# A change to a kernel

A Trainium2 kernel in Tile. Each change is traced through the code before it is run; then its result is given, and at the end why.

## The inputs

From the reference program:

~~~python
D_MODEL = 1024
BATCH = 1
SEQ = 1024
DEPTH = 1
DEC_BATCH = 1
DEC_SEQ = 1024
PAST_LEN = 128
BRANCH_W = D_MODEL // 2
N_BRANCH = 4
CONV_W = 4
NORM_EPS = 1e-6
LRU_W = BRANCH_W
LRU_BLOCKS = 4
LRU_BLOCK_W = LRU_W // LRU_BLOCKS
LRU_C = 8.0
GLA_HEADS = 4
GLA_DK = BRANCH_W // 2 // GLA_HEADS
GLA_DV = BRANCH_W // GLA_HEADS
GLA_RANK = 16
GLA_TAU = 16.0
GLA_CHUNK = 64
DN_HEADS = 4
DN_DK = BRANCH_W // DN_HEADS
DN_DV = BRANCH_W // DN_HEADS
DN_CHUNK = 64
S5_GROUP_W = 16
S5_GROUPS = BRANCH_W // S5_GROUP_W
S5_STATE = 64
IN_WIDTHS = (
    LRU_W, LRU_W,
    GLA_HEADS * GLA_DK, GLA_HEADS * GLA_DK, GLA_HEADS * GLA_DV, BRANCH_W, 2 * GLA_RANK,
    3 * BRANCH_W, BRANCH_W, 4 * DN_HEADS,
    BRANCH_W, BRANCH_W,
)
D_IN = sum(IN_WIDTHS)
kernel_name = 'hybrid_bidir_rglru_gla_gdn_s5'
_first_inputs = setup_inputs
_narrow_inputs = setup_inputs
~~~

The reference program's inputs, by name, type and shape:

~~~text
x_prompt: float32 [1, 1024, 1024]
x_sample: float32 [1, 1024, 1024]
norm_g: float32 [1, 1024]
w_in: float32 [1, 1024, 5680]
lru_conv_w: float32 [1, 4, 512]
lru_conv_b: float32 [1, 512]
lru_w_a: float32 [1, 2, 4, 128, 128]
lru_b_a: float32 [1, 2, 512]
lru_w_x: float32 [1, 2, 4, 128, 128]
lru_b_x: float32 [1, 2, 512]
lru_lambda: float32 [1, 2, 512]
gla_w_up: float32 [1, 2, 16, 256]
gla_b_up: float32 [1, 2, 256]
gla_norm_g: float32 [1, 128]
dn_conv_w: float32 [1, 4, 1536]
dn_a_log: float32 [1, 2, 4]
dn_dt_bias: float32 [1, 2, 4]
dn_norm_g: float32 [1, 128]
s5_lambda_re: float32 [1, 2, 32, 64]
s5_lambda_im: float32 [1, 2, 32, 64]
s5_log_dt: float32 [1, 2, 32]
s5_b_re: float32 [1, 2, 32, 64, 16]
s5_b_im: float32 [1, 2, 32, 64, 16]
s5_c_re: float32 [1, 2, 32, 16, 64]
s5_c_im: float32 [1, 2, 32, 16, 64]
s5_d: float32 [1, 512]
s5_w_glu: float32 [1, 512, 512]
s5_b_glu: float32 [1, 512]
w_branch: float32 [1, 4, 512, 1024]
w_merge_gate: float32 [1, 4, 1024, 1024]
b_merge_gate: float32 [1, 4, 1024]
w_out: float32 [1, 1024, 1024]
final_norm_g: float32 [1024]
~~~

## The kernel

This version passes the check below. Parts that the changes do not touch are left out, as marked.

~~~python
from contextlib import ExitStack
import concourse.bass as bass
import concourse.tile as tile
from concourse import mybir
from concourse._compat import with_exitstack
F32 = mybir.dt.float32
F32R = mybir.dt.float32r
I32 = mybir.dt.int32
AF = mybir.ActivationFunctionType
ALU = mybir.AluOpType
AX = mybir.AxisListType
PSUM = bass.MemoryType.PSUM
DRAM = bass.MemoryType.DRAM
D = 1024
T = 1024
W = 512
NT = T // 128
EPS = 1e-6
BIG = 1e30
LRU_X, LRU_G = 0, 512
GLA_Q, GLA_K, GLA_V, GLA_G, GLA_LR = 1024, 1280, 1536, 2048, 2560
DN_QKV, DN_G, DN_BA = 2592, 4128, 4640
S5_U, S5_G = 4656, 5168
# ... lines 24 to 29 stand in the diff
    def pool(name, bufs=1, space=None, stack=ctx, side=None):
        kw = {} if space is None else {"space": space}
        if side:
# ... lines 33 to 46 stand in the diff
                    self.at = (line[0], i)
# ... lines 48 to 55 stand in the diff
    ps = {}
    def banks(stack, **nb):
        ps["pool"] = pool(nm("psp"), 1, PSUM, stack)
        ps["nb"] = nb
    def bank(tag):
        return ps["pool"].tile([128, 512], F32, tag=tag, bufs=ps["nb"][tag], name=nm(tag))
    def weave(*gens):
        live = [[(x[2:] or (0.0,))[0], (1.0 - (x[2:] or (0.0,))[0]) / x[0], x[1]] for x in gens]
# ... lines 64 to 72 stand in the diff
                          reason="program order")
    def mm(*a, **kw):
        PE.matmul(*a, **kw)
    def transpose(*a):
        PE.transpose(*a)
    def act(out, in_, func, **kw):
        return S.activation(out=out, in_=in_, func=func, **kw)
    def tt(eng, out, a, b, op):
        eng.tensor_tensor(out, a, b, op)
    def ts(eng, out, a, s1, s2, o1, o2=None):
        if o2 is None:
            eng.tensor_scalar(out, a, s1, None, o1)
        else:
            eng.tensor_scalar(out, a, s1, s2, o1, o2)
    def stt(out, a, s, b, o1, o2):
        V.scalar_tensor_tensor(out, a, s, b, o1, o2)
# ... lines 89 to 91 left out
    HALVES = (slice(0, 512), slice(512, 1024))
    def nm(p):
        cnt[0] += 1
        return f"{p}{cnt[0]}"
# ... lines 96 to 144 left out
        for _ in range(3):
# ... lines 146 to 151 left out
        return tc.high_priority(offset=n)
    def split_tile(pl, size, srcs, n, tag="w", rb=2, hb=2, to=None):
        raw = pl.tile([128, size], F32, tag=tag + "raw", bufs=rb, name=nm("raw"))
        if to:
            hi, lo = to
# ... lines 157 to 166 stand in the diff
        per = min(kt, size // m)
        out = []
        for q in range(0, kt, per):
            def srcs(raw, q=q):
                yield (raw[:, :per * m].rearrange("p (k c) -> p k c", k=per),
                       src[(k0 + q) * 128:(k0 + q + per) * 128, c0:c0 + m].rearrange("(k p) c -> p k c", p=128))
            hi, lo = split_tile(pl, size, srcs, per * m, "w", rb, hb)
            for k in range(per):
                out.append((hi[:, k * m:(k + 1) * m], lo[:, k * m:(k + 1) * m]))
# ... lines 176 to 185 stand in the diff
    def mm3(out, ws, xs):
        run(mm3_steps(out, ws, xs))
    def put_y(y, s, n, b):
        dma(ysp[s, n, b * 128:(b + 1) * 128], y)
    w_in = A["w_in"][0]
# ... lines 191 to 197 left out
    qkv_d = dr.tile([8, 4, 128, T], F32, name="qkv_d")
    gat_d = dr.tile([8, 128, T], F32, name="gat_d")
# ... lines 200 to 206 left out
    def make_xn(s, st, bufs=1):
        xp = pool(f"xp{s}", bufs, stack=st)
        ss = xp.tile([128, NT], F32, name=f"ss{s}")
        xn = [xnp.tile([128, 2, T], F32R, tag=f"xn{k}", name=f"xn{s}_{k}") for k in range(8)]
        def gen():
            for g in range(2):
# ... lines 213 to 219 left out
                ms = xp.tile([128, 4], F32, tag="ms", name=nm("ms"))
# ... lines 221 to 224 left out
                for k in range(8):
# ... lines 226 to 229 left out
                    act(xn[k][:, 0, c], p, AF.Copy, scale=norm_g[:, k:k + 1])
                    stt(xn[k][:, 1, c], p, norm_g[:, k:k + 1], xn[k][:, 0, c].bitcast(F32),
                        ALU.mult, ALU.subtract)
# ... lines 233 to 252 stand in the diff
                    mm(p[:, :256], a, b, start=(n == 0), stop=(n == 23))
                    n += 1
            with soon():
                evac(i, p[:, :256])
    def gate_steps(xn, wp, c0, out):
        def evac(hf, sl, p):
# ... lines 259 to 279 stand in the diff
        raw = pl_.tile([128, size], F32, tag="wraw", bufs=rb, name=nm("raw"))
        v = raw.rearrange("p (k c) -> p k c", k=8)
        for c0, n, col0 in ((0, 32, GLA_LR), (32, 16, DN_BA), (48, 16, DN_BA)):
# ... lines 283 to 291 left out
        for sl in HALVES:
            p = bank("pj")
            for k, w in enumerate(ws):
                if k:
                    mm(p[:48], w[:, 0:48], xn[k][:, 1, sl], start=False, stop=False)
                mm(p[:112], w, xn[k][:, 0, sl], start=(k == 0), stop=(k == 7))
                if k == 0:
                    mm(p[:48], w[:, 0:48], xn[k][:, 1, sl], start=False, stop=False)
# ... lines 300 to 306 stand in the diff
        pv = p[:, 0:384].rearrange("p (c x) -> p c x", c=8)
        z = pl.tile([128, 2, 2, 4, 8], F32, name=f"z{s}")
# ... lines 309 to 317 left out
        act(e, e, AF.Exp, scale=-1.0)
        lp = log1p_acc(pl, e, [128, 128], "z")
        lnb = pl.tile([128, 64], F32, name=f"lnb{s}")
        stt(lnb, zf[:, 0:64], 0.0, lp[:, 0:64], ALU.min, ALU.subtract)
# ... lines 322 to 327 stand in the diff
        gd = gf.rearrange("p (d x) -> p d x", d=2)
        ts(V, g[:, :, 0], gd, 196608.0, None, ALU.add)
        ts(V, g[:, :, 0], g[:, :, 0], 196608.0, None, ALU.subtract)
# ... lines 331 to 336 stand in the diff
        mm(pg[:, 64:128], t_lo, f2(g[:, 1]), start=True, stop=True)
        mm(pg[:, 128:256], ones, g.rearrange("p d x y -> p (d x y)"), start=True, stop=True)
        GG = pl.tile([128, 2, 2, 2, 32], F32, name=f"GG{s}")
        V.tensor_copy(GG.rearrange("p a d x y -> p (a d x y)"), pg[:, 0:256])
# ... lines 341 to 403 stand in the diff
            p = bank("cr")
            for c in range(4):
                transpose(p[:, c * 128:(c + 1) * 128], qs[:, g, c * 128:(c + 1) * 128], ident)
            i = act(LN[:, 0, g * 16:(g + 1) * 16].rearrange("p (r c) -> p r c", c=4),
                    p.rearrange("p (c r x) -> p r c x", c=4, x=32)[:, :, :, 0], AF.Ln, bias=eps_t)
        act(LN[:, 1], LN[:, 1], AF.Ln, bias=eps_t)
        last_ln[:] = [i]
    def dn_rows(s, pr, LN, pl):
        wt = lambda shape, tag: pl.tile(shape, F32, tag=tag, name=nm(tag))
# ... lines 413 to 450 left out
        pr.update(scl=scl, sch=sch, ex=ex)
# ... lines 452 to 455 left out
        wt = lambda shape, tag, bufs=None: pl.tile(shape, F32, tag=tag, name=nm(tag), bufs=bufs)
        slab = lambda: pl.tile([128, T], F32, tag="sl", bufs=8, name=nm("sl"))
# ... lines 458 to 519 left out
        of = lambda t_, b: t_[b * 64:b * 64 + 64, 0:256].rearrange("p (q x) -> p q x", q=4)
# ... lines 521 to 588 left out
        wt = lambda shape, tag, bufs=None: pl.tile(shape, F32, tag=tag, name=nm(tag), bufs=bufs)
        slab = lambda: pl.tile([128, T], F32, tag="sl", bufs=9, name=nm("sl"))
# ... lines 591 to 596 left out
        at, qd = [], []
# ... lines 598 to 615 left out
        for g4 in range(2):
# ... lines 617 to 625 left out
        X = []
# ... lines 627 to 684 left out
    def norm_out(pl, tag, ots, ng, sg, dst, sq, on, wait=1, wait2=0):
        wt = lambda shape, tag: pl.tile(shape, F32, tag=tag, name=nm(tag))
# ... lines 687 to 700 left out
        for g4 in range(2):
            p = bank(tag)
            for c in range(4):
                transpose(p[:, c * 128:(c + 1) * 128], on3[:, g4 * 4 + c], ident)
            sl = slice(g4 * 512, (g4 + 1) * 512)
            stt(y[:, sl], p, ng[:, 0:1], sg[:, sl], ALU.mult, ALU.mult)
# ... lines 707 to 788 stand in the diff
            for hf in range(2):
                sl = slice(hf * 512, (hf + 1) * 512)
                p = bank("gl")
# ... lines 792 to 821 left out
            for g4 in range(2):
                p = bank("gl")
                for c in range(4):
# ... lines 825 to 831 stand in the diff
                p = bank("gl")
# ... lines 833 to 841 left out
            for i in range(1, NT - 1):
                c = i if d == 0 else 7 - i
                cn = c + 1 if d == 0 else c - 1
                stt(Smd[:, cn], Smd[:, c], sm[:, 1, c:c + 1], Smd[:, cn], ALU.mult, ALU.add)
# ... lines 846 to 858 stand in the diff
            pz = [bank("gl").rearrange("p (c d n) -> p c d n", c=2, d=2) for h in range(2)]
            for j in range(2):
                cs = slice((c2 + j) * 128, (c2 + j + 1) * 128)
# ... lines 862 to 865 left out
            for h in range(2):
                sc = wt([128, 2, 128], f"sc{h}")
# ... lines 868 to 873 stand in the diff
                cs = slice(c * 128, (c + 1) * 128)
                o = slice(j * 128, (j + 1) * 128)
                use = [d for d in range(2) if (c > 0 if d == 0 else c < 7)]
                for n, d in enumerate(use):
                    for h in range(2):
                        mm(po[h][:, o], qd[d][hp[h], cs], Sm[d][hp[h], c], start=(n == 0), stop=False)
                for h in range(2):
# ... lines 881 to 887 stand in the diff
            for e in ends:
                run(e) if _ else next(e)
# ... lines 890 to 894 left out
    def cmul(ore, oim, are, aim, bre, bim, ta, tb, eng=V):
# ... lines 896 to 902 left out
    def s5_rot(rot, pl):
        for qd in range(NQ):
            gs = slice(qd * 4, qd * 4 + 4)
            E = pl.tile([128, 3, 4, 128], F32, tag="E", name=nm("E"))
            V.memset(E[:, 0, :, 0:1], 1.0)
            V.memset(E[:, 1, :, 0:1], 0.0)
            for lv in range(7):
                m = 1 << lv
                b0, b1 = bc(rot[:, 0, lv, gs], m), bc(rot[:, 1, lv, gs], m)
                e0, e1 = E[:, 0, :, 0:m], E[:, 1, :, 0:m]
                f0, f1 = E[:, 0, :, m:2 * m], E[:, 1, :, m:2 * m]
                tv = pl.tile([128, 4, 64], F32, tag="tm", name=nm("tm"))[:, :, 0:m]
                tv2 = pl.tile([128, 4, 64], F32, tag="tm2", name=nm("tm2"))[:, :, 0:m]
                if lv == 0:
                    for ri in range(2):
                        V.tensor_copy(E[:, ri, :, 1:2], rot[:, ri, 0, gs].unsqueeze(2))
                    continue
                tt(V, f0, e0, b0, ALU.mult)
                tt(V, tv, e1, b1, ALU.mult)
                tt(V, f0, f0, tv, ALU.subtract)
                tt(G, f1, e0, b1, ALU.mult)
                tt(G, tv2, e1, b0, ALU.mult)
                tt(G, f1, f1, tv2, ALU.add)
            G.tensor_copy(E[:, 2], bc(rot[:, 0, 7, gs], 128))
            G.memset(E[0:64, 2, :, 0:1], 0.0)
            G.memset(E[64:128, 2, :, 127:128], 0.0)
            yield
            dma(rot_d[qd], E)
    def s5_setup(pl, rot):
# ... lines 932 to 935 left out
        lre, lim = t32(), t32()
# ... lines 937 to 942 stand in the diff
        ldt = t32()
        for d in range(2):
            dma(ldt[d * 64:(d + 1) * 64], A["s5_log_dt"][0, d].partition_broadcast(64))
# ... lines 946 to 967 left out
        act(cs, r, AF.Sin, scale=0.5)
# ... lines 969 to 978 left out
        are, aim = pw[:, 0, 1], pw[:, 1, 1]
# ... lines 980 to 1000 left out
        for _ in range(3):
# ... lines 1002 to 1006 left out
        with ExitStack() as st:
# ... lines 1008 to 1018 left out
            cc = ep.tile([128, 2, 32, 16], F32, name="s5cc")
            for i, nme in enumerate(("s5_c_re", "s5_c_im")):
                p = bank("st")
                for b in range(4):
# ... lines 1023 to 1028 stand in the diff
            for ri in range(2):
                for t_ in range(8):
                    V.tensor_copy(pwo[0:64, 0, ri, :, t_], pw[0:64, ri, 7 - t_])
# ... lines 1032 to 1038 left out
            for qd in range(NQ):
                gs = slice(qd * 4, qd * 4 + 4)
                prod = {}
                for io, src in ((0, bb), (1, cc)):
# ... lines 1043 to 1057 left out
                    tt(eng, M[:, :, 1], M[:, :, 1], tq4, ALU.add)
                    if io == 1:
                        ts(eng, M[:, :, 1], M[:, :, 1], -1.0, None, ALU.mult)
# ... lines 1061 to 1066 stand in the diff
                    for g in range(4):
                        transpose(p[:, g * 128:(g + 1) * 128],
# ... lines 1069 to 1071 left out
                for ri in range(2):
                    V.tensor_copy(CA[0:64, ri, :, 8:15], Mo[0:64, :, ri, 0:7])
# ... lines 1074 to 1079 stand in the diff
                        mm(p[g * 32:g * 32 + 16, 0:240], bb[:, ri, qd * 4 + g],
                           CA[:, ri, g].rearrange("p l i -> p (l i)"), start=(ri == 0), stop=(ri == 1))
# ... lines 1082 to 1089 left out
    def s5_core(s, xn, wp, pl):
        wt = lambda shape, tag, bufs=None: pl.tile(shape, F32, tag=tag, name=nm(tag), bufs=bufs)
        def u_block(b):
# ... lines 1093 to 1109 stand in the diff
                for g in range(4):
                    mm(p[:, g * 128:(g + 1) * 128], tin[:, g, ri], uT[:, g], start=True, stop=True)
                pz.append(p.rearrange("p (g n) -> p g n", g=4))
            return uT, E, pz
        def scan(qd, uT, E, pz):
# ... lines 1115 to 1144 left out
        def tail(qd, uT, tk, tout, s0, s1):
# ... lines 1146 to 1153 left out
            act(zt[0][:, qd % 2 * 4:qd % 2 * 4 + 4], p.rearrange("p (g c) -> p g c", g=4), AF.Gelu_apprx_tanh)
            if qd % 2 == 1:
# ... lines 1156 to 1173 stand in the diff
                sg = fp.tile([128, 512], F32, tag=tag, bufs=2, name=nm("fg"))
                act(sg, p, AF.Sigmoid, bias=bmg[:, n, m:m + 1])
                dma(gs_d[s, n, m, :, sl], sg)
            yield from proj_steps(xn, wp, A["w_merge_gate"][0, n], m * 128, 128, ev)
            done.add((s, n, m))
# ... lines 1179 to 1205 left out
    def beside(gen, n, other):
        for i, _ in enumerate(gen):
            if i % n == n - 1:
                next(other, None)
            yield
        run(other)
# ... lines 1212 to 1215 left out
                sg = yp.tile([128, 512], F32, tag="sg", bufs=2, name=nm("sg"))
# ... lines 1217 to 1238 left out
                sg = yp.tile([128, 512], F32, tag="sg", bufs=2, name=nm("sg"))
# ... lines 1240 to 1243 left out
                    sg = yp.tile([128, 512], F32, tag="sg", bufs=2, name=nm("sg"))
# ... lines 1245 to 1266 left out
        for hf, sl in enumerate(HALVES):
# ... lines 1268 to 1318 left out
                        def srcs(raw, k=k, cs=cs):
                            yield raw, A["w_out"][0, k * 128:(k + 1) * 128, cs]
# ... lines 1321 to 1326 left out
            if not tail:
                finish(0, 4)
# ... lines 1329 to 1342 stand in the diff
    wp = (pool("wp"), 512, 2, 4)
    ident = cp.tile([128, 128], F32, name="ident")
    G.memset(ident, 0.0)
    G.affine_select(out=ident, in_=ident, pattern=[[-1, 128]], compare_op=ALU.not_equal,
                    fill=1.0, base=0, channel_multiplier=1)
    norm_g = col(A["norm_g"][0], 8, "norm_g")
    with ExitStack() as st:
        banks(st, cr=8)
        xn, g = make_xn(0, st, 2)
        weave((2, g))
    def last_part(s, mg, me):
        xn = None
# ... lines 1355 to 1362 left out
    for s in range(nseq):
        if s:
            xn = last_part(s - 1, mg, me)
        with ExitStack() as br:
            fp = pool(f"fg{s}", 1, stack=br)
            bp = pool(f"bp{s}", 1, stack=br)
            with ExitStack() as st:
# ... lines 1370 to 1372 left out
                if s == 0:
                    with ExitStack() as st2:
                        sp = pool("small", 1, stack=st2)
                        ones = cp.tile([128, 128], F32, name="ones")
# ... lines 1377 to 1399 left out
                        dn_cw = cp.tile([128, 12, 4], F32, name="dn_cw")
# ... lines 1401 to 1406 left out
                        lru_cw = cp.tile([128, 4, 4], F32, name="lru_cw")
# ... lines 1408 to 1423 left out
                        sp8 = cp.tile([128, 8], F32, name="sp8")
# ... lines 1425 to 1433 left out
                        sp8n = cp.tile([128, 8], F32, name="sp8n")
                        ts(V, sp8n, sp8, -1.0, None, ALU.mult)
                        gla_bn = cp.tile([128, 2, 2], F32, name="gla_bn")
                        ts(V, gla_bn, gla_bu, -1.0, None, ALU.mult)
# ... lines 1438 to 1471 stand in the diff
        with ExitStack() as st:
            banks(st, pj=3, cr=1, r0=1, r1=1, ot=2)
            yp = pool(f"my{s}", 1, stack=st)
            with ExitStack() as s2:
                cpl = pool(f"dr{s}", 1, stack=s2)
                cor = chain(*(dn_core2(s, h, xn, pr, cpl) for h in range(4)))
                later = [(2, m) for m in range(7, 0, -1)]
                parts = []
                branch = lambda n: load_split(lambda b: ysp[s, n, b * 128:(b + 1) * 128], yp)
                for x, e, n in zip((3, 1, 1, 1), (6, 2, 2, 2), (None, 0, 1, 3)):
                    blk, later = later[:x], later[x:]
                    ys, ld = load_split(lambda b: z_d[s, b], yp) if n is None else branch(n)
# ... lines 1484 to 1487 left out
                steps = 96 + 96 + 3 * 64 + 16 * sum((s, n, m) not in done for n in (0, 1, 3) for m in range(8))
                each = 110
# ... lines 1490 to 1496 stand in the diff
        'lru_w_x', 'lru_b_x', 'lru_lambda', 'gla_w_up', 'gla_b_up', 'gla_norm_g', 'dn_conv_w',
# ... lines 1498 to 1519 left out
~~~

## The check

Each version is built for the chip and then run in the instruction-level simulator with its race detector on. The run must end, and the outputs must be finite and agree with the reference within bounds. A version can fail by a data race, a semaphore race, a deadlock, NaN or inf, wrong values, a read of memory that it has not written, or a refusal by the build. The simulator fills memory that was never written with NaN and refuses most reads of bytes that still belong to an earlier tile. Tile gives a tile its slot at its first write; tiles of one tag take their slots in the order in which the code first writes them, while other ready work may be reordered; a deadlock over slots is found when the kernel is built.

## Change 1, to the kernel above

~~~diff
--- before.py
+++ after.py
@@ -24,6 +24,96 @@
 G5 = 32
 TC = 8
 NQ = 8
+class Clock:
+    NEUTRAL = ("Copy", "Square", "Abs", "Relu", "Identity")
+    def __init__(self):
+        self.t = dict.fromkeys("PVSGD", 0.0)
+        self.ready, self.used, self.birth, self.slots, self.stored = {}, {}, {}, {}, {}
+        self.acc, self.behind, self.func = 0.0, 0, None
+    def new(self, key, bufs, name):
+        q = self.slots.setdefault(key, [])
+        if len(q) >= bufs:
+            self.birth[name] = self.used.get(q[-bufs], 0.0)
+        q.append(name)
+    @staticmethod
+    def free(ap):
+        n = 1
+        for _, k in ap.ap[1:]:
+            n *= k
+        return n
+    @staticmethod
+    def region(ap):
+        lo = hi = ap.offset
+        for st, k in ap.ap:
+            lo, hi = lo + min(0, st * (k - 1)), hi + max(0, st * (k - 1))
+        return lo, hi
+    def cost(self, eng, what, out, ins, kw):
+        n = max([self.free(x) for x in ins] + [self.free(out)])
+        if eng == "P":
+            n = self.free(ins[-1])
+            if what == "transpose":
+                return 109.0
+            if ins[0].dtype == F32R:
+                return n / 2.4 + 13.6
+            return 2 * max(n / 1.2 + 4, self.free(ins[0]) / 1.2 + 4)
+        if eng == "V":
+            if "scan" in what:
+                return 300 + 2.25 * n
+            return 90 + 1.15 * n
+        if eng == "G":
+            return 320 + 2.1 * n if what == "tensor_tensor" else 150 + n
+        f = kw.get("func")
+        f = getattr(f, "name", str(f)) if f is not None else "Copy"
+        table = 0.0
+        if f not in self.NEUTRAL and f != self.func:
+            self.func, table = f, 1280.0
+        return 200 + 0.84 * n + table
+    def op(self, eng, what, a, kw):
+        aps = [x for x in a if hasattr(x, "tensor")] + [x for k, x in kw.items() if k != "out" and hasattr(x, "tensor")]
+        out = kw["out"] if "out" in kw else aps.pop(0)
+        now, name = self.t["P"], out.tensor.name
+        r = max(self.birth.get(name, 0.0), self.ready.get(name, 0.0))
+        for x in aps:
+            r = max(r, self.ready.get(x.tensor.name, 0.0))
+        dur = self.cost(eng, what, out, aps, kw)
+        if eng == "P":
+            start = max(now, r)
+            self.t["P"] = start + dur
+            done = start + dur + 230
+        else:
+            done = max(r, self.t[eng], now) + dur + 130
+            self.t[eng] = max(self.t[eng], now) + dur
+        self.note(name, aps, done)
+    def note(self, name, aps, done):
+        if self.behind:
+            done = self.t["P"]
+        self.ready[name] = max(self.ready.get(name, 0.0), done)
+        for x in (name, *(x.tensor.name for x in aps)):
+            self.used[x] = max(self.used.get(x, 0.0), done)
+        if not self.behind:
+            self.acc = max(self.acc, done)
+    def move(self, out, src):
+        now = self.t["P"]
+        r = max(now, self.birth.get(out.tensor.name, 0.0))
+        if src.space == DRAM:
+            lo, hi = self.region(src)
+            for l2, h2, t in self.stored.get(src.tensor.name, ()):
+                if l2 <= hi and lo <= h2:
+                    r = max(r, t)
+        else:
+            r = max(r, self.ready.get(src.tensor.name, 0.0))
+        n = 4.0
+        for _, k in out.ap:
+            n *= k
+        done = max(r, self.t["D"]) + 2300 + n / 180
+        self.t["D"] = max(self.t["D"], now) + n / 180
+        if out.space == DRAM:
+            self.stored.setdefault(out.tensor.name, []).append((*self.region(out), done))
+            self.used[src.tensor.name] = max(self.used.get(src.tensor.name, 0.0), done)
+        else:
+            self.note(out.tensor.name, (), done)
+class At(float):
+    pass
 @with_exitstack
 def tile_hybrid_trunk(ctx: ExitStack, tc: tile.TileContext, A):
     nc = tc.nc
@@ -33,14 +123,23 @@
             kw["side"] = side
         if space is not DRAM:
             kw["reuse_waits"] = "tile"
-        return stack.enter_context(tc.tile_pool(name=name, bufs=bufs, **kw))
+        return Pool(stack.enter_context(tc.tile_pool(name=name, bufs=bufs, **kw)), bufs)
+    clk = Clock()
+    class Pool:
+        def __init__(self, p, bufs):
+            self.p, self.bufs = p, bufs
+        def tile(self, *a, **kw):
+            t = self.p.tile(*a, **kw)
+            clk.new((id(self), kw.get("tag") or kw.get("name")), kw.get("bufs") or self.bufs, t.tensor.name)
+            return t
     class Line:
-        def __init__(self, eng, on=True):
-            self.eng, self.on, self.at = eng, on, None
+        def __init__(self, eng, key, on=True):
+            self.eng, self.key, self.on, self.at = eng, key, on, None
         def __getattr__(self, name):
             f = getattr(self.eng, name)
             def call(*a, **kw):
                 i = f(*a, **kw)
+                clk.op(self.key, name, a, kw)
                 if line[0] and self.on:
                     if self.at and self.at[0] == line[0]:
                         after(i, self.at[1])
@@ -48,8 +147,10 @@
                 return i
             return call
     line = [0]
-    V, S, G, PE = Line(nc.vector, False), Line(nc.scalar, False), Line(nc.gpsimd, False), Line(nc.tensor)
-    dma = nc.sync.dma_start
+    V, S, G, PE = Line(nc.vector, "V", False), Line(nc.scalar, "S", False), Line(nc.gpsimd, "G", False), Line(nc.tensor, "P")
+    def dma(out, src):
+        clk.move(out, src)
+        return nc.sync.dma_start(out, src)
     cp = pool("const")
     dr = pool("dram", space=DRAM)
     xnp = pool("xnp")
@@ -64,9 +165,48 @@
         while live:
             e = min(live, key=lambda x: x[0])
             try:
-                e[0] += e[1] * (next(e[2]) or 1.0)
+                x = next(e[2])
+                e[0] += e[1] * (x if isinstance(x, (int, float)) and x and not isinstance(x, At) else 1.0)
             except StopIteration:
                 live.remove(e)
+    class Chain:
+        def __init__(self, gen):
+            self.gen, self.at, self.acc, self.dense, self.live = gen, 0.0, 0.0, False, True
+        def when(self):
+            return self.at() if callable(self.at) else self.at
+        def step(self):
+            clk.acc = 0.0
+            try:
+                x = next(self.gen)
+            except StopIteration:
+                self.live, x = False, "E"
+            self.acc = max(self.acc, clk.acc)
+            self.dense = x == "D"
+            if not self.dense:
+                self.at = x if isinstance(x, At) or callable(x) else self.acc
+                self.acc = 0.0
+    def mesh(chains, fill=None):
+        line[0] = nm("l")
+        chains, fill, holder = [Chain(g) for g in chains], fill and Chain(fill), None
+        while live := [x for x in chains if x.live]:
+            now = clk.t["P"]
+            small = [x for x in live if not x.dense and (w := x.when()) is not None and w <= now]
+            x = small[0] if small else holder
+            if x is None:
+                dense = [x for x in live if x.dense] or ([fill] if fill and fill.live else [])
+                if dense:
+                    x = dense[0]
+                else:
+                    x = min((x for x in live if x.when() is not None), key=lambda x: x.when())
+            x.step()
+            if x.dense:
+                holder = x
+            elif holder is x:
+                holder = None
+        while fill and holder is fill:
+            fill.step()
+            holder = fill if fill.dense else None
+        line[0] = 0
     def after(i, j):
         tc.add_manual_dep(i.ins, j.ins.name,
                           mybir.DependencyInfo(mybir.DependencyClass.NoSync, mybir.DependencyReason.DATA),
@@ -157,10 +297,12 @@
         else:
             hi = pl.tile([128, size], F32R, tag=tag + "hi", bufs=hb, name=nm("hi"))
             lo = pl.tile([128, size], F32R, tag=tag + "lo", bufs=hb, name=nm("lo"))
+        clk.behind += 1
         for view, src in srcs(raw):
             dma(view, src)
         S.copy(hi[:, :n], raw[:, :n])
         tt(G, lo[:, :n], raw[:, :n], hi[:, :n].bitcast(F32), ALU.subtract)
+        clk.behind -= 1
         return hi, lo
     def wcols(wp, src, k0, kt, c0, m):
         pl, size, rb, hb = wp
@@ -176,10 +318,10 @@
         return out
     def mm3_steps(out, ws, xs):
         for k, (wh, wl) in enumerate(ws):
+            yield "D"
             xh, xl = xs(k)
             for n, (a, b) in enumerate(((wh, xh), (wh, xl), (wl, xh))):
                 mm(out, a, b, start=(k == 0 and n == 0), stop=(k == len(ws) - 1 and n == 2))
-            yield
     def run(gen):
         for _ in gen:
             pass
@@ -233,20 +375,22 @@
                 yield
         return xn, gen()
     def proj_steps(xn, wp, src, c0, m, evac, tag="pj"):
+        yield "D"
         ws = wcols(wp, src, 0, 8, c0, m)
         for hf, sl in enumerate(HALVES):
             p = bank(tag)
             yield from mm3_steps(p[:m], ws, lambda k: (xn[k][:, 0, sl], xn[k][:, 1, sl]))
             with soon():
                 evac(hf, sl, p[:m])
-    def proj_cm(*a):
-        run(proj_steps(*a))
     def proj_tok(xn, wp, src, c0, toks, evac):
+        yield "D"
         ws = wcols(wp, src, 0, 8, c0, 256)
         for i, tsl in enumerate(toks):
             p = bank("pj")
             n = 0
             for k in range(8):
+                if k % 2 == 0:
+                    yield "D"
                 wh, wl = ws[k]
                 xh, xl = xn[k][:, 0, tsl], xn[k][:, 1, tsl]
                 for a, b in ((xh, wh), (xh, wl), (xl, wh)):
@@ -259,21 +403,20 @@
             act(out[:, sl], p, AF.Sigmoid)
             tt(V, out[:, sl], out[:, sl], p, ALU.mult)
         yield from proj_steps(xn, wp, w_in, c0, 128, evac)
-    def gate_block(*a):
-        run(gate_steps(*a))
     def conv_in(xn, wp, up, c0):
         V.memset(up[:, 0:2], 0.0)
         V.memset(up[:, T + 2:T + 3], 0.0)
         def evac(hf, sl, p):
             S.copy(up[:, 2 + hf * 512:2 + (hf + 1) * 512], p)
-        proj_cm(xn, wp, w_in, c0, 128, evac)
+        yield from proj_steps(xn, wp, w_in, c0, 128, evac)
     def conv(out, up, cw, bias=None):
+        n = out.shape[1]
         if bias is None:
-            ts(V, out, up[:, 0:T], cw[:, 0:1], None, ALU.mult)
+            ts(V, out, up[:, 0:n], cw[:, 0:1], None, ALU.mult)
         else:
-            ts(V, out, up[:, 0:T], cw[:, 0:1], bias, ALU.mult, ALU.add)
+            ts(V, out, up[:, 0:n], cw[:, 0:1], bias, ALU.mult, ALU.add)
         for j in range(1, 4):
-            stt(out, up[:, j:j + T], cw[:, j:j + 1], out, ALU.mult, ALU.add)
+            stt(out, up[:, j:j + n], cw[:, j:j + 1], out, ALU.mult, ALU.add)
     def misc(s, xn, wp, pl):
         t = pl.tile([48, T], F32, name=f"misc{s}")
         pl_, size, rb, hb = wp
@@ -300,7 +443,7 @@
             S.copy(t[:, sl], p[64:112])
             tt(V, t[:, sl], t[:, sl], p[:48], ALU.add)
         return t
-    def dn_prep(s, ms, pl):
+    def dn_prep(s, ms, pr, pl):
         p = bank("cr")
         for c in range(NT):
             transpose(p[:, c * 48:(c + 1) * 48], ms[:, c * 128:(c + 1) * 128], ident[0:48, 0:48])
@@ -322,6 +465,7 @@
         g = pl.tile([128, 2, 2, 32], F32, name=f"g{s}")
         gf = pl.tile([128, 64], F32, name=f"gf{s}")
         stt(gf, zf[:, 64:128], 0.0, lp[:, 64:128], ALU.max, ALU.add)
+        yield
         gv = gf.rearrange("p (x c) -> p x c", c=8)
         tt(V, gv, gv, bc(dn_ea, 8), ALU.mult)
         ts(V, gf, gf, -1.0, -256.0, ALU.mult, ALU.max)
@@ -331,6 +475,7 @@
         tt(V, g[:, :, 1], gd, g[:, :, 0], ALU.subtract)
         beta = cp.tile([128, 64], F32, tag="beta", name=f"beta{s}")
         act(beta, lnb, AF.Exp)
+        yield
         pg = bank("cr")
         f2 = lambda a: a.rearrange("p x y -> p (x y)")
         mm(pg[:, 0:64], t_up, f2(g[:, 0]), start=True, stop=True)
@@ -341,63 +486,66 @@
         dec = cp.tile([128, 2, 32], F32, tag="dec", name=f"dec{s}")
         tt(V, dec, GG[:, 1, :, 0], GG[:, 1, :, 1], ALU.add)
         act(dec, dec, AF.Exp)
-        return dict(G=GG, lnb=lnb.rearrange("p (d x) -> p d x", d=2), beta=beta, dec=dec.rearrange("p d x -> p (d x)"))
-    def dn_proj(s, xn, wp, pl, LN, rows, pr, ms, tp):
+        pr.update(G=GG, lnb=lnb.rearrange("p (d x) -> p d x", d=2), beta=beta, dec=dec.rearrange("p d x -> p (d x)"))
+    def dn_proj(s, xn, wp, pl, LN, pr, tp):
         wt = lambda shape, tag, bufs=2: pl.tile(shape, F32, tag=tag, name=nm(tag), bufs=bufs)
-        def first(h, i):
-            up = wt([128, T + 4], "dup")
-            conv_in(xn, wp, up, DN_QKV + i * 512 + h * 128)
-            cv = wt([128, T], "dcv")
-            conv(cv, up, dn_cw[:, i * 4 + h])
-            sg = wt([128, T], "dsg")
-            act(sg, cv, AF.Sigmoid)
-            tt(G, cv, cv, sg, ALU.mult)
-            return cv, sg
-        def second(h, i, cv, sg):
-            u = s * 4 + h
-            if i < 2:
-                dma(qkv_d[u, i], cv)
-            if i == 0:
-                act(sg, cv, AF.Square)
-                p = bank("sm")
-                rows = [slice(32 * (h % 2 * 2 + hf), 32 * (h % 2 * 2 + hf) + 1) for hf in range(2)]
-                for r, sl in zip(rows, HALVES):
-                    mm(p[r], ones[:, 0:1], sg[:, sl], start=True, stop=True)
-                for r in rows:
-                    S.copy(qs[r, h // 2], p[r])
-            if i >= 1:
-                dst = wt([128, 8, 128], "dtk")
-                for g4 in range(2):
-                    p = bank("cr")
-                    for c in range(4):
-                        cc = g4 * 4 + c
-                        transpose(p[:, c * 128:(c + 1) * 128], cv[:, cc * 128:(cc + 1) * 128], ident)
-                    S.copy(dst[:, g4 * 4:g4 * 4 + 4], p.rearrange("p (c n) -> p c n", c=4))
-                dma(qkv_d[u, 1 + i].rearrange("p (c n) -> p c n", c=8), dst)
-                if i == 1:
-                    act(sg, dst.rearrange("p c n -> p (c n)"), AF.Square)
-                    V.tensor_reduce(LN[:, 1, h * 8:h * 8 + 8], sg.rearrange("p (c n) -> p c n", c=8), AX.X, ALU.add)
+        made = []
+        def first():
+            for h in range(4):
+                for i in range(3):
+                    if len(made) > 1:
+                        yield lambda: 0.0 if len(made) < 2 else None
+                    up = wt([128, T + 4], "dup")
+                    yield from conv_in(xn, wp, up, DN_QKV + i * 512 + h * 128)
+                    cv = wt([128, T], "dcv")
+                    conv(cv, up, dn_cw[:, i * 4 + h])
+                    sg = wt([128, T], "dsg")
+                    act(sg, cv, AF.Sigmoid)
+                    clk.acc = 0.0
+                    tt(G, cv, cv, sg, ALU.mult)
+                    made.append((h, i, cv, sg, clk.acc))
+                gt = wt([128, T], "dgt", 1)
+                yield from gate_steps(xn, wp, DN_G + h * 128, gt)
+                dma(gat_d[s * 4 + h], gt)
+        def second():
+            for _ in range(12):
+                yield lambda: made[0][4] if made else None
+                h, i, cv, sg, _ = made[0]
+                u = s * 4 + h
+                if i < 2:
+                    dma(qkv_d[u, i], cv)
+                if i == 0:
+                    act(sg, cv, AF.Square)
+                    yield
+                    p = bank("sm")
+                    rows = [slice(32 * (h % 2 * 2 + hf), 32 * (h % 2 * 2 + hf) + 1) for hf in range(2)]
+                    for r, sl in zip(rows, HALVES):
+                        mm(p[r], ones[:, 0:1], sg[:, sl], start=True, stop=True)
+                    for r in rows:
+                        S.copy(qs[r, h // 2], p[r])
+                if i >= 1:
+                    dst = wt([128, 8, 128], "dtk")
+                    for g4 in range(2):
+                        p = bank("cr")
+                        for c in range(4):
+                            cc = g4 * 4 + c
+                            transpose(p[:, c * 128:(c + 1) * 128], cv[:, cc * 128:(cc + 1) * 128], ident)
+                        S.copy(dst[:, g4 * 4:g4 * 4 + 4], p.rearrange("p (c n) -> p c n", c=4))
+                    dma(qkv_d[u, 1 + i].rearrange("p (c n) -> p c n", c=8), dst)
+                    if i == 1:
+                        act(sg, dst.rearrange("p c n -> p (c n)"), AF.Square)
+                        V.tensor_reduce(LN[:, 1, h * 8:h * 8 + 8], sg.rearrange("p (c n) -> p c n", c=8), AX.X, ALU.add)
+                made.pop(0)
+                if (h, i) == (3, 1):
+                    yield
+                    dn_norms(qs, LN)
+                    rows_ = dn_rows(s, pr, LN, tp)
+                    next(rows_)
+                    yield
+                    run(rows_)
         qs = pl.tile([128, 2, 512], F32, name=nm("qs"))
         G.memset(qs, 0.0)
-        pend = None
-        for h in range(4):
-            for i in range(4):
-                if (h, i) == (0, 1):
-                    pr.update(dn_prep(s, ms, tp))
-                if i < 3:
-                    new = (h, i) + first(h, i)
-                else:
-                    new = None
-                    if h == 3:
-                        dn_norms(qs, LN)
-                        next(rows)
-                    gt = wt([128, T], "dtk")
-                    gate_block(xn, wp, DN_G + h * 128, gt)
-                    dma(gat_d[s * 4 + h], gt)
-                if pend:
-                    second(*pend)
-                pend = new
-                yield
+        return second(), first()
     last_ln = []
     def dn_norms(qs, LN):
         for g in range(2):
@@ -707,82 +855,79 @@
             if wait2 and g4 == 0:
                 yield wait2
         put_y(y, *dst)
-    def lru_block(s, b, xn, wp, pl):
-        two = ("r", "i", "sg")
+    def lru_all(s, xn, wp, pl):
+        two = ("r", "i")
         wt = lambda shape, tag, dt=F32: pl.tile(shape, dt, tag=tag, name=nm(tag), bufs=2 if tag in two else 1)
-        up = wt([128, T + 4], "up")
-        conv_in(xn, wp, up, LRU_X + b * 128)
-        yield
-        xc = wt([128, T], "xc")
-        conv(xc, up, lru_cw[:, b], lru_cb[:, b:b + 1])
-        xh, xl = wt([128, T], "xh", F32R), wt([128, T], "xl", F32R)
-        S.copy(xh, xc)
-        tt(G, xl, xc, xh.bitcast(F32), ALU.subtract)
-        def srcs(raw):
-            v = raw[:, :512].rearrange("p (a d c) -> p a d c", a=2, d=2)
-            yield v[:, 0], A["lru_w_a"][0, :, b].rearrange("d i j -> i d j")
-            yield v[:, 1], A["lru_w_x"][0, :, b].rearrange("d i j -> i d j")
-        hi, lo = split_tile(pl, 512, srcs, 512, "lw", 1, 1)
-        sg = wt([128, T], "sg")
-        gate = gate_steps(xn, wp, LRU_G + b * 128, sg)
-        def half():
-            for _ in range(8):
-                next(gate, None)
-        half()
-        yield 0.4
-        hv = []
-        for d in range(2):
-            gts = []
-            for gi, bias in ((0, lru_ba), (1, lru_bx)):
-                r = wt([128, T], ("r", "i")[gi])
-                mi = slice((gi * 2 + d) * 128, (gi * 2 + d + 1) * 128)
-                for hf in range(2):
-                    sl = slice(hf * 512, (hf + 1) * 512)
-                    p = bank("lr")
-                    for n, (a, x) in enumerate(((hi, xh), (hi, xl), (lo, xh))):
-                        mm(p, a[:, mi], x[:, sl], start=(n == 0), stop=(n == 2))
-                    act(r[:, sl], p, AF.Sigmoid, bias=bias[:, d, b:b + 1])
-                gts.append(r)
-                if gi == 0:
-                    if d == 0:
-                        half()
-                        run(gate)
-                    yield 0.4
-            r, ig = gts
-            j = d * 4 + b
-            tt(G, ig, ig, xc, ALU.mult)
-            a = wt([128, T], "a")
-            act(a, r, AF.Exp, scale=sp8n[:, j:j + 1])
-            act(r, r, AF.Tanh, scale=sp8[:, j:j + 1])
-            a2 = wt([128, T + 4], "up")[:, 0:T]
-            act(a2, a, AF.Square)
-            stt(r, a2, 1.0, r, ALU.add, ALU.mult)
-            act(r, r, AF.Sqrt)
-            tt(V, ig, ig, r, ALU.mult)
-            if d == 0:
-                V.tensor_tensor_scan(ig, a, ig, 0.0, ALU.mult, ALU.add)
-            else:
-                V.tensor_tensor_scan(ig[:, ::-1], a[:, ::-1], ig[:, ::-1], 0.0, ALU.mult, ALU.add)
-            hv.append(ig)
+        def front(b):
+            up = wt([128, T + 4], "up")
+            yield from conv_in(xn, wp, up, LRU_X + b * 128)
+            xc = wt([128, T], "xc")
+            xh, xl = wt([128, T], "xh", F32R), wt([128, T], "xl", F32R)
+            cb = lru_cb[:, b:b + 1]
+            for sl in HALVES:
+                conv(xc[:, sl], up[:, sl.start:sl.stop + 3], lru_cw[:, b], cb)
+                S.copy(xh[:, sl], xc[:, sl])
+                tt(G, xl[:, sl], xc[:, sl], xh[:, sl].bitcast(F32), ALU.subtract)
+            def srcs(raw):
+                v = raw[:, :512].rearrange("p (a d c) -> p a d c", a=2, d=2)
+                yield v[:, 0], A["lru_w_a"][0, :, b].rearrange("d i j -> i d j")
+                yield v[:, 1], A["lru_w_x"][0, :, b].rearrange("d i j -> i d j")
+            hi, lo = split_tile(pl, 512, srcs, 512, "lw", 1, 1)
+            return xc, xh, xl, hi, lo
+        def products(b, xc, xh, xl, hi, lo):
+            r, ig = ([wt([128, T], t_) for _ in range(2)] for t_ in two)
+            for d in range(2):
+                for gi, (dst, bias) in enumerate(((r[d], lru_ba), (ig[d], lru_bx))):
+                    mi = slice((gi * 2 + d) * 128, (gi * 2 + d + 1) * 128)
+                    for sl in HALVES:
+                        p = bank("lr")
+                        for n, (a, x) in enumerate(((hi, xh), (hi, xl), (lo, xh))):
+                            mm(p, a[:, mi], x[:, sl], start=(n == 0), stop=(n == 2))
+                        act(dst[:, sl], p, AF.Sigmoid, bias=bias[:, d, b:b + 1])
+                    yield At(0.0)
+                tt(G, ig[d], ig[d], xc, ALU.mult)
+            return r, ig
+        def scans(b, r, ig):
+            sg = wt([128, T], "sg")
+            gate = gate_steps(xn, wp, LRU_G + b * 128, sg)
+            for d in range(2):
+                j = d * 4 + b
+                a = wt([128, T], "a")
+                act(a, r[d], AF.Exp, scale=sp8n[:, j:j + 1])
+                act(r[d], r[d], AF.Tanh, scale=sp8[:, j:j + 1])
+                a2 = wt([128, T], "a2")
+                act(a2, a, AF.Square)
+                stt(r[d], a2, 1.0, r[d], ALU.add, ALU.mult)
+                act(r[d], r[d], AF.Sqrt)
+                tt(V, ig[d], ig[d], r[d], ALU.mult)
+                h = ig[d]
+                if d == 0:
+                    V.tensor_tensor_scan(h, a, h, 0.0, ALU.mult, ALU.add)
+                else:
+                    V.tensor_tensor_scan(h[:, ::-1], a[:, ::-1], h[:, ::-1], 0.0, ALU.mult, ALU.add)
+            yield from gate
+            tt(G, ig[0], ig[0], ig[1], ALU.add)
+            tt(V, sg, ig[0], sg, ALU.mult)
+            put_y(sg, s, 0, b)
+        new = yield from front(0)
+        for b in range(4):
             yield
-        tt(G, hv[0], hv[0], hv[1], ALU.add)
-        tt(V, sg, hv[0], sg, ALU.mult)
-        put_y(sg, s, 0, b)
-        yield 0.01
+            got = yield from products(b, *new)
+            if b < 3:
+                new = yield from front(b + 1)
+            yield from scans(b, *got)
     def gla_pair(s, pr, xn, ms, wp, pl):
         wt = lambda shape, tag, dt=F32: pl.tile(shape, dt, tag=tag, name=nm(tag))
         q, k = wt([128, T], "q"), wt([128, T], "k")
         for t_, c0 in ((q, GLA_Q), (k, GLA_K)):
             def ev(hf, sl, p, t_=t_):
                 S.copy(t_[:, sl], p)
-            proj_cm(xn, wp, w_in, c0 + pr * 128, 128, ev)
-            yield
+            yield from proj_steps(xn, wp, w_in, c0 + pr * 128, 128, ev)
         vt = wt([128, 8, 256], "vt")
         def evv(i, p):
             V.tensor_copy(vt[:, i], p)
-        proj_tok(xn, wp, w_in, GLA_V + pr * 256,
-                 [slice(c * 128, (c + 1) * 128) for c in range(NT)], evv)
-        yield
+        yield from proj_tok(xn, wp, w_in, GLA_V + pr * 256,
+                            [slice(c * 128, (c + 1) * 128) for c in range(NT)], evv)
         qd, ki, Sm = [], [], []
         for d in range(2):
             Ab, Rl = wt([128, T], "Ab"), wt([128, T], "Rl")
@@ -825,7 +970,7 @@
                     cc = g4 * 4 + c
                     transpose(p[:, c * 128:(c + 1) * 128], k_[:, cc * 128:(cc + 1) * 128], ident)
                 S.copy(kT[:, g4 * 4:g4 * 4 + 4], p.rearrange("p (c n) -> p c n", c=4))
-            yield 0.3
+            yield
             Smd = wt([128, 8, 128], f"Sm{d}")
             own = (slice(0, 4), slice(4, 7)) if d == 0 else (slice(4, 8), slice(1, 4))
             for cg in own:
@@ -846,13 +991,14 @@
             use_c = slice(1, 8) if d == 0 else slice(0, 7)
             tt(V, Smd[:, use_c], Smd[:, use_c], bc(sm[:, 0, use_c], 128), ALU.mult)
             Sm.append(Smd)
-            yield
+            if d == 0:
+                yield At(0.0)
         sgs = []
         for h in range(2):
             sg = wt([128, T], "qk"[h])
-            gate_block(xn, wp, GLA_G + (pr * 2 + h) * 128, sg)
+            yield from gate_steps(xn, wp, GLA_G + (pr * 2 + h) * 128, sg)
             sgs.append(sg)
-            yield
+        yield
         ot = [wt([128, 8, 128], "kT"), wt([128, 8, 128], "Rl")]
         hp = [slice(0, 64), slice(64, 128)]
         for c2 in range(0, NT, 2):
@@ -868,6 +1014,7 @@
                 tt(V, sc, pz[h][:, :, 1], dmul.unsqueeze(1).to_broadcast([128, 2, 128]), ALU.mult)
                 V.copy_predicated(sc, m_su.unsqueeze(1).to_broadcast([128, 2, 128]), pz[h][:, :, 0])
                 scs.append(sc)
+            yield
             po = [bank("gl") for h in range(2)]
             for j in range(2):
                 c = c2 + j
@@ -881,7 +1028,8 @@
                     mm(po[h][:, o], scs[h][:, j], vt[:, c, h * 128:(h + 1) * 128], start=False, stop=True)
             for h in range(2):
                 S.copy(ot[h][:, c2:c2 + 2], po[h][:, 0:256].rearrange("p (c n) -> p c n", c=2))
-            yield
+            yield At(0.0)
+        yield
         ends = [norm_out(pl, "gl", [ot[h]], gla_ng, sgs[h], (s, 1, pr * 2 + h), wt([128, T], ("Ab", "qd0")[h]),
                          ot[h].rearrange("p c n -> p (c n)")) for h in range(2)]
         for _ in range(2):
@@ -937,6 +1085,7 @@
         for src, dst in ((A["s5_lambda_re"], lre), (A["s5_lambda_im"], lim)):
             ld = pl.tile([32, 2, 64], F32, tag="lld", name=nm("lld"))
             dma(ld, src[0].rearrange("d g p -> g d p"))
+            yield
             p = bank("st")
             transpose(p[:, 0:32], ld.rearrange("g d p -> g (d p)"), ident[0:32, 0:32])
             V.tensor_copy(dst, p[:, 0:32])
@@ -1023,6 +1172,7 @@
                     ld = ep.tile([128, 2, 64], F32, tag="cld", name=nm("cld"))
                     for d in range(2):
                         dma(ld[:, d], A[nme][0, d, b * 8:(b + 1) * 8].rearrange("g i p -> (g i) p"))
+                    yield
                     transpose(p[:, b * 128:(b + 1) * 128], ld.rearrange("x d p -> x (d p)"), ident)
                 V.tensor_copy(cc[:, i].rearrange("p g i -> p (g i)"), p)
             pwo = ep.tile([128, 2, 2, 32, 8], F32, name="s5pwo")
@@ -1061,6 +1211,7 @@
                     prod[io] = M
                 Mi, Mo = prod[0], prod[1]
                 dma(tout_d[qd], Mo.rearrange("p g r t i -> p g r (t i)"))
+                yield
                 Ti = ep.tile([128, 4, 2, 128], F32, tag="Ti", name=nm("Ti"))
                 for ri in range(2):
                     p = bank("st")
@@ -1074,6 +1225,7 @@
                     V.tensor_copy(CA[64:128, ri, :, 0:7], Mo[64:128, :, ri, 1:8])
                     ts(V, CA[:, ri, :, 7], cc[:, ri, gs], 1.0 if ri == 0 else -1.0, None, ALU.mult)
                 Kt = ep.tile([16, 4, 240], F32, tag="Kt", name=nm("Kt"))
+                yield
                 p = bank("st")
                 for ri in range(2):
                     for g in range(4):
@@ -1093,17 +1245,18 @@
             ub = wt([128, 8, 128], "ub")
             def ev(hf, sl, p):
                 S.copy(ub[:, :, hf * 64:(hf + 1) * 64], p.rearrange("p (c t) -> p t c", t=8))
-            for i, _ in enumerate(proj_steps(xn, wp, w_in, S5_U + b * 128, 128, ev)):
-                if i % 4 == 3:
-                    yield 0.2
+            yield from proj_steps(xn, wp, w_in, S5_U + b * 128, 128, ev)
             dma(u_d[s, b].rearrange("g (j t) c -> (g j) t c", t=8), ub)
-        def head(qd):
+        def load(qd):
             tin = wt([128, 4, 2, 128], "tin")
             uT = wt([128, 4, 128], "uT", 2)
             E = wt([128, 3, 4, 128], "E", 2)
+            clk.acc = 0.0
             dma(uT, u_d[s, qd // 2, qd % 2 * 4:qd % 2 * 4 + 4].rearrange("g x c -> x g c"))
             dma(tin, tin_d[qd])
             dma(E, rot_d[qd])
+            return At(clk.acc), tin, uT, E
+        def head(tin, uT, E):
             pz = []
             for ri in range(2):
                 p = bank("s5")
@@ -1156,18 +1309,21 @@
                 for t_ in range(8):
                     dma(z_d[s, qd // 2].rearrange("(g i) t c -> t i g c", g=8)[t_], zt[0][t_ * 16:(t_ + 1) * 16])
         yield from u_block(0)
-        pend = None
+        pend, t = None, 0.0
         for qd in range(NQ):
+            at, *got = load(qd)
             if qd % 2 == 0 and qd < NQ - 2:
                 yield from u_block(qd // 2 + 1)
-            new = head(qd)
-            yield 0.1
+            yield at
+            new = head(*got)
             if pend:
+                yield At(t)
                 tail(*pend)
+            clk.acc = 0.0
             pend = (qd, *scan(qd, *new))
-            yield 0.9
+            t = clk.acc
+        yield At(t)
         tail(*pend)
-        yield 0.1
     def pre_gates(s, blocks, xn, wp, fp, tag="fg"):
         for n, m in blocks:
             def ev(hf, sl, p):
@@ -1329,14 +1485,10 @@
     nseq = 2
     done = set()
     pre = [[(n, m) for m in (1, 5, 3, 7, 2, 6, 4) for n in (0, 1, 3)] + [(0, 0)] for _ in range(2)]
-    def blocks(gen, n):
-        for i, _ in enumerate(gen):
-            if i % n == n - 1:
-                yield
-    def early(s, n, start, xn, wp, fp):
-        r, pre[s] = pre[s][:n], pre[s][n:]
-        return [(n, blocks(pre_gates(s, r, xn, wp, fp), 16), start)] if n else []
-    NP = ((2, 0, 11, 4, 2, 3, 3), (0, 0, 10, 4, 2, 4, 2))
+    def gates(s, xn, wp, fp):
+        while pre[s]:
+            yield from pre_gates(s, [pre[s].pop(0)], xn, wp, fp)
+            yield "E"
     def chain(*gens):
         for g in gens:
             yield from g
@@ -1438,34 +1590,26 @@
                 pr = {}
                 LN = tp.tile([128, 2, 32], F32, name=nm("LN"))
                 dp = pool(f"dp{s}", 1, stack=st)
-                rows = dn_rows(s, pr, LN, tp)
-                todo = [(16, dn_proj(s, xn, wp, dp, LN, rows, pr, ms, tp))]
-                todo += early(s, NP[s][0], 0.2, xn, wp, fp)
+                todo = [dn_prep(s, ms, pr, tp), *dn_proj(s, xn, wp, dp, LN, pr, tp)]
                 if s == 0:
                     rot = bp.tile([128, 2, 8, 32], F32, name="rot")
-                    todo.append((8, s5_setup(pool("s5s", 1, stack=st), rot)))
-                weave(*todo)
-                weave(*early(s, NP[s][1], 0, xn, wp, fp))
-                run(rows)
+                    todo.append(s5_setup(pool("s5s", 1, stack=st), rot))
+                mesh(todo, gates(s, xn, wp, fp))
             with ExitStack() as st:
                 banks(st, pj=3, lr=2, dn=3)
                 pl = pool(f"lru{s}", 1, stack=st)
                 cpl = pool(f"dc{s}", 1, stack=st)
-                lru = chain(*(lru_block(s, b, xn, wp, pl) for b in range(4)))
                 cor = chain(*(dn_core1(s, p, pr, cpl) for p in range(2)))
-                todo = [(30, cor), (16, lru), *early(s, NP[s][2], 0.15, xn, wp, fp)]
+                todo = [cor, lru_all(s, xn, wp, pl)]
                 if s == 0:
-                    todo.append((8, s5_rot(rot, pool("s5e", 1, stack=st)), 0.1))
-                weave(*todo)
-                weave(*early(s, NP[s][3], 0, xn, wp, fp))
+                    todo.append(s5_rot(rot, pool("s5e", 1, stack=st)))
+                mesh(todo, gates(s, xn, wp, fp))
             with ExitStack() as st:
                 banks(st, pj=3, gl=3, s5=2)
                 spl = pool(f"s5p{s}", 1, stack=st)
                 pl = pool(f"gla{s}", 1, stack=st)
                 gla = chain(*(gla_pair(s, p, xn, ms, wp, pl) for p in range(2)))
-                weave((54, gla), (12, s5_core(s, xn, wp, spl)),
-                      *early(s, NP[s][4], 0.3, xn, wp, fp),
-                      *early(s, NP[s][5], 0.85, xn, wp, fp))
+                mesh([s5_core(s, xn, wp, spl), gla], gates(s, xn, wp, fp))
         me = ExitStack()
         mp = pool(f"mg{s}", 1, stack=me, side="right")
         mg = [mp.tile([128, T], F32, name=f"mg{s}_{m}") for m in range(8)]
@@ -1490,7 +1634,7 @@
                 weave((4 * each, cor), (steps, mer))
                 line[0] = 0
             ys, ld = branch(2)
-            run(beside(pre_gates(s, later[:NP[s][6]], xn, wp, yp, "sg"), 2, ld))
+            run(beside(pre_gates(s, later[:3 - s], xn, wp, yp, "sg"), 2, ld))
             run(merge(s, 2, xn, mg, wp, yp, ys))
     last_part(nseq - 1, mg, me)
 _INS = ['x_prompt', 'x_sample', 'norm_g', 'w_in', 'lru_conv_w', 'lru_conv_b', 'lru_w_a', 'lru_b_a',
~~~

### Trace

1. Hunks in order.
   - `Clock` is a build-time time estimate.
   - `Pool` wraps tile pools. `Line` gains a key and calls `clk.op`. `dma` calls `clk.move`.
   - `weave` tolerates string yields. `Chain` and `mesh` are new, and `mesh` sets `line[0]`.
   - `split_tile` brackets its work with `clk.behind`.
   - `mm3_steps`, `proj_steps` and `proj_tok` yield "D" before their work. `conv_in` becomes a generator and `conv` takes its width from `out`.
   - `dn_prep` becomes a generator filling `pr`. `dn_proj` splits into `second` and `first` (tags dup, dcv, dsg, dtk, dgt).
   - `lru_block` becomes `lru_all` (new tag a2; tag sg single). `gla_pair` yields inside its projections.
   - `s5_setup` gains yields. `s5_core` splits `load` from `head`. `gates` replaces `early`. Three phases use `mesh`.

2. New names. `Pool` and `clk` are bound before `cp = pool("const")` calls them. `Clock.op` takes `kw["out"]` or the first AP. For "P", `ins[-1]` is the moving operand of `matmul(out, a, b)`. A memset has `ins` empty, and `cost` still has `self.free(out)`. These values steer the order of emission. Whether every omitted `dma` call is positional cannot be seen.

3. Can `dn_proj` read a stale `cv`? dcv and dsg have 2 slots. `first` waits when `len(made) > 1`, and `second` pops only after its last use of `cv, sg`. Item 0 takes slot 0, item 1 slot 1, item 2 starts after pop 0; item 11 behaves alike. `made` empty blocks `second` only, and `made` full blocks `first` only, so `min(...)` in `mesh` always has a candidate. The `yield` after the Square for i == 0 comes before the pop. This closes.

4. Is `pr` filled before `dn_rows(s, pr, LN, tp)`? That call follows pop (3,1), after eleven projections. `dn_prep` has three short steps and is preferred as a `small` chain once its estimated time is reached, so it finishes early. `qs` and `LN[:, 1]` have all heads by then, since (3,0) and (3,1) precede.

5. `conv` in halves: `up[:, sl.start:sl.stop + 3]` is 515 wide, n = 512, and j = 3 reads 3:515. The second half reads columns 512..1026, and the last, `T + 2`, is set by the memset. This closes.

6. `lru_all`: r and i have two slots each and both directions are allocated in `products(b)`. `products(b+1)` writes them after `scans(b)`, whose reads are emitted earlier. `front(b+1)` rewrites xc, xh and lw after `products(b)` has emitted all readers. This closes.

7. `s5_setup`: the added yields sit between a DMA and its transpose in one chain, and only this chain uses tag "st". `load` moves the loads of uT and E ahead of `u_block`; tin is a single slot, and `head` of the previous qd has already been emitted. u_d for block 0 is stored before `load(0)`; block 1 is stored at qd 0, before `load(2)`. This closes.

8. PE order. `Line` does `after(i, self.at[1])` whenever `line[0]` is nonzero, with PE on. `mesh` runs `line[0] = nm("l")`. So in all three phases every PE instruction now carries a NoSync edge to the preceding one, and the scheduler cannot move a matmul forward. The old `weave` calls there show no setting of `line[0]`; after the other visible `weave`, of `cor` and `mer`, it is reset to 0.

9. How many projections can be open at once? In `mesh`, `x = small[0] if small else holder`, then `if x.dense: holder = x`. Suppose fill is the holder, mid-projection, and a waiting chain becomes ready and its step ends in "D". The holder moves to that chain. Fill stays dense but is resumed only when no holder and no other dense chain remain. So an open projection can be suspended with its weights live.

10. Weight slots: `wp = (pool("wp"), 512, 2, 4)`, so tags "whi" and "wlo" have 4 slots each. `proj_steps` with m = 128 has per = min(8, 512 // 128) = 4, so two hi tiles and two lo tiles. `proj_tok` asks `wcols(..., c0, 256)`: per = 2, so four hi and four lo tiles, every slot. All four stay live through the token loop, because each token walks k = 0..7.

11. Phases 1 and 2: only `first` (or `lru_all`) plus fill are dense. Suspended fill holds 2 and the chain uses 2 at a time. With slots from a free pool that is 4 of 4, and the chain's own next projection reuses its own two. That fits.

12. Phase 3, start: s5 steps to "D" before its `wcols`, then gla, also ready at 0.0, steps to "D" and takes the holder. gla runs q (2), k (2) and `proj_tok` (4) while nothing else is open. This fits. Afterwards s5 begins block 0 while gla waits.

13. Phase 3, middle: after d = 1 gla goes into `gate_steps` and can displace s5 mid-block: 2 + 2, still within 4. If fill is suspended too, s5 holds 2 and fill holds 2, and the gate's two have no slot.

14. Phase 3, second pair: gla's last waits before it are the two `yield 8` of the loop over `ends`, the second after `norm_out` ends, and in the step after that the chain's next projection yields "D". While gla waits, PE is given to s5's `u_block` or to fill. If either is mid-projection, it holds 2 hi slots and loses the holder. gla then stays dense through q, k and `proj_tok`, each yield between them being "D". The third `wcols` tile needs a slot held by the suspended block. Does anything release it earlier? A release depends on all accessors, including the suspended matmuls. Those are emitted after `proj_tok`, and by step 8 are ordered behind its matmuls on PE. Matmul k = 4 of token 0 waits for the tile, the tile for the suspended matmuls, and they for matmul k = 4. That is a cycle.

15. Correction to the certainty of step 14: it needs a block open at that moment. `pre[s]` has 22 entries, and the earlier phases may consume many. s5 has four `u_block` calls, the last at qd = 4. Blocks are sixteen "D" steps long, so a wait ending within one is likely but not proven; two sequences give two chances.

16. PSUM: pj = 3 covers s5, gla and fill at one open group each. Separate tiles occupy separate banks, so an interleaved `start` clears no other group's bits, as the Trainium skill's PSUM page gives the zero region as one bank.

17. Weighing: values and initialisation close in the places traced. The riskiest change is a forced PE order joined to suspended projections over four weight slots, where `proj_tok` needs all four. The forecast is a deadlock over slots found when the kernel is built; a pass remains possible if the estimated clock never suspends a block there.

Verdict before the run: it deadlocks (chance of passing: 38 in 100).

### Result

The version deadlocked.

~~~text
DeadlockException: Deadlock detected!
Tile hi1049_6510 (needed by I-6513, InstTensorCopy from kernel.py::141) is waiting for a slot of tag 'whi' of pool 'wp' (bufs=4); all of that tag's slots are held by hi1013_6373, hi1016_6379, hi1024_6416, hi1027_6422.
Tile raw1091_6736 (needed by I-6739, InstDMACopy from kernel.py::153) is waiting for a slot of tag 'wraw' of pool 'wp' (bufs=2); all of that tag's slots are held by raw1048_6509, raw1051_6515.
Tile tin1069_6640 (needed by I-6644, InstDMACopy from kernel.py::153) is waiting for a slot of tag 'tin' of pool 's5p0' (bufs=1); all of that tag's slots are held by tin1044_6502.
Tile tout1059_6606 (needed by I-6608, InstDMACopy from kernel.py::153) is waiting for a slot of tag 'tout' of pool 's5p0' (bufs=1); all of that tag's slots are held by tout1034_6468.
Tile tk1060_6607 (needed by I-6609, InstDMACopy from kernel.py::153) is waiting for a slot of tag 'tk' of pool 's5p0' (bufs=1); all of that tag's slots are held by tk1035_6469.
Tile uT1070_6641 (needed by I-6643, InstDMACopy from kernel.py::153) is waiting for a slot of tag 'uT' of pool 's5p0' (bufs=2); all of that tag's slots are held by uT1007_6354, uT1045_6503.
Tile E1089_6731 (needed by I-6734, InstDMACopy from kernel.py::153) is waiting for a slot of tag 'E' of pool 's5p0' (bufs=2); all of that tag's slots are held by E1046_6504, E1071_6642.
If the tiles on a line above must be live at the same time, raise bufs= for their tag or give some of them another tag.
  line 1660, in kernel: with _tile.TileContext(nc, schedule_with_timeline_sim=True) as tc:
~~~

## Trying a fix

Steps 9 and 13 found this: hi1013_6373 with hi1016_6379 and hi1024_6416 with hi1027_6422 fit two suspended projections, filling tag 'whi' (bufs=4), while hi1049_6510 begins a third. The other waits likely follow. `mesh` must keep the holder until its projection closes; step 14's cycle closes too.

~~~diff
--- before.py
+++ after.py
@@ -200,5 +200,5 @@
                     x = min((x for x in live if x.when() is not None), key=lambda x: x.when())
             x.step()
-            if x.dense:
+            if x.dense and holder in (None, x):
                 holder = x
             elif holder is x:
~~~

Every `wcols` in the meshed phases follows a "D" yield, so a chain arriving there now waits until the holder reaches another kind of yield. One projection is open at a time, needing at most four hi tiles, which even `proj_tok` gets. No tile or byte is added. A fill block can no longer be left unfinished when the chains end. The emission order shifts, and races or value faults in left-out lines, hidden by the failed build, remain the risk. Chance of passing: 80 in 100.

The patched version passed the check.

The run confirms the holder rule; the version was not run on a chip. The patch cures the fault: with one projection open at a time, the cyclic wait over weight slots cannot form. It gives up letting a ready chain displace an open block, of fill or of another chain, even where two pairs fit. The last number in `wp = (pool("wp"), 512, 2, 4)` is another place: eight would cover 2 + 2 + 4, if SBUF has room.

## Why change 1 failed

The rule that decides the case is that a slot is released only after every access to its tile; it is Tile's rule. The order on PE comes from the code, through `line[0]` and `after`. Before the change the `weave` calls of these three phases show no setting of `line[0]`, so another block's matmuls could run ahead, and `conv_in`, `proj_cm`, `gate_block` and `proj_tok` ran whole within one step.

On a chip. The build stops while the instructions are being ordered, so no program exists and nothing reaches a chip.

The trace in hindsight. The forecast was right. Steps 8, 9 and 13 decided it: forced PE order, displacement of an open holder, and two blocks of two filling four slots.

The roles in step 13 differ: there "the gate's two have no slot", while here the waiting tile is, by the names beside it (tin1044, uT1045, E1046), that of an s5 `u_block`, likely behind gla and fill. Steps 14 and 17 stressed `proj_tok` needing all four slots. The reported deadlock did not come that way, since the waiting tile is, by the names beside it, that of an s5 `u_block`, not one of `proj_tok`. The patched version rules out both ways.

Step 15 is false in "Blocks are sixteen "D" steps long": `proj_steps` yields one "D" and then eight for each of two halves, seventeen. Its doubt whether a block is open at the wrong moment is settled: two were. Step 7 is false in saying that the added yields of `s5_setup` sit between a DMA and its transpose: that holds for the loads of `ld`, but one yield follows the store to `tout_d` and one stands before the matmuls for `Kt`. Step 4 counts only the q, k and v projections; three gate projections precede that call as well. None of these touches the verdict. The run of the patched version showed no second fault.

To carry over. When a static interleaver fixes engine order across generators sharing a tagged pool, count the slots held by every generator that can be suspended mid-block, and check whether a newcomer can displace a holder that still owns tiles.
